# A change to a kernel

A Trainium2 kernel in raw Bass. Each change is traced through the code before it is run; then its result is given, and at the end why.

## The inputs

From the reference program:

~~~python
D_MODEL = 1024
BATCH = 1
SEQ = 256
DEPTH = 2
LRU_WIDTH = D_MODEL // 2
LRU_HEADS = 8
LRU_HEAD_DIM = LRU_WIDTH // LRU_HEADS
CONV_WIDTH = 4
LRU_C = 8.0
RWKV_WIDTH = D_MODEL // 2
RWKV_HEAD_DIM = 64
RWKV_HEADS = RWKV_WIDTH // RWKV_HEAD_DIM
DECAY_LORA = 64
AAA_LORA = 64
GATE_LORA = 128
RWKV_IN = 3 * RWKV_WIDTH + DECAY_LORA + AAA_LORA + GATE_LORA
EVEN_IN = 2 * LRU_WIDTH + RWKV_IN
GN_EPS = 64e-5
DIFF_HEAD_DIM = 64
DIFF_HEADS = D_MODEL // (2 * DIFF_HEAD_DIM)
DIFF_V_DIM = 2 * DIFF_HEAD_DIM
QKV_DIM = 2 * DIFF_HEADS * 2 * DIFF_HEAD_DIM + DIFF_HEADS * DIFF_V_DIM
ROPE_DIM = DIFF_HEAD_DIM // 4
ROPE_THETA = 500000.0
Q_BLOCK = 128
FFN_DIM = 2816
N_EXPERTS = 8
TOP_K = 2
EXPERT_DIM = 3584
RMS_EPS = 1e-6
F32 = jnp.float32
GRID_W = 64
CTX_LEN = 256
QBLK = 128
ROPE_THETA_2 = 10000.0
EPS = 1e-6
POOL_GROUPS = 4
POOL_CH = 64
POOL_DIM = POOL_GROUPS * POOL_CH
POOL_WINDOWS = (2, 4, 8, 16)
HEAD_DIM = 64
GQA_HEADS = 12
GQA_KV_HEADS = 4
MLA_HEADS = 8
MLA_V = 64
def setup_inputs(seed=0):
    out = dict(first_inputs(seed))
    for name, value in second_inputs(seed + 1).items():
        if name != "x":
            out[name + "_2"] = value
    return out
def setup_inputs(seed=0):
    import zlib
    import numpy as np
    out = dict(_drawn_inputs(seed))
    spreads = {}
    factors = {'e_gate_a_b': 8.0,
     'e_gate_x_b': 8.0,
     'e_k_k': 4.963,
     'e_k_a': 2.825,
     'e_gn_w': 3.714,
     'e_gn_b': 3.824,
     'o_k_norm': 3.162,
     'o_lambda_q1': 2.693,
     'o_subln': 3.998,
     'ctx_2': 3.295,
     'l0_ada_b_2': 4.057,
     'l0_norm_mix_2': 5.975,
     'l0_norm_ffn_2': 2.684,
     'l0_pool_scale_2': 5.824,
     'l0_q_gain_2': 8.0,
     'l0_k_gain_2': 8.0,
     'l1_ada_b_2': 4.533,
     'l1_norm_mix_2': 8.0,
     'l1_norm_ffn_2': 2.964,
     'l1_mla_q_a_gain_2': 8.0,
     'l1_mla_kv_a_gain_2': 8.0,
     'l1_mla_w_uq_2': 4.619,
     'l1_mla_q_gain_2': 8.0,
     'l1_mla_k_gain_2': 8.0,
     'l1_na_q_gain_2': 8.0,
     'l1_na_k_gain_2': 8.0,
     'l1_na_rpb_2': 40.765}
    for name, (base, spread) in spreads.items():
        noise = np.random.default_rng([zlib.crc32(name.encode()), seed]).standard_normal(out[name].shape)
        drawn = base * np.exp(spread * noise) if base else spread * noise
        out[name] = jnp.asarray(drawn.astype(out[name].dtype))
    for name, factor in factors.items():
        out[name] = (out[name] * factor).astype(out[name].dtype)
    return out
~~~

## The kernel

This version passes the check below. Parts that the changes do not touch are left out, as marked.

~~~python
import math
import numpy as np
import concourse.bass as bass
from concourse import mybir
from contextlib import ExitStack
P = 128
D = 1024
KD = D // P
T = 256
NT = T // P
F_FFN = 2816
N_EXP = 8
# ... lines 13 to 65 left out
CONSTS = [("ident", 128), ("headones", 128), ("ones", 128), ("mask4", 512), ("level", 6 * 128),
# ... lines 67 to 77 left out
def program(nc, x_in, ctx_in, pos_in, pack_in, const_in, band_in, bias_in, stream_in, out):
# ... lines 79 to 87 left out
    with ctx:
# ... lines 89 to 103 left out
        with nc.sbuf_tensor("arena", [P, ARENA], f32) as arena:
# ... lines 105 to 110 left out
        psum = ctx.enter_context(nc.psum_tensor("psum", [P, 8, 512], f32))
        sems = {}
        def sem(name):
            if name not in sems:
                sems[name] = ctx.enter_context(nc.semaphore(name))
            return sems[name]
# ... lines 117 to 137 left out
        ident = cst("ident")
# ... lines 139 to 252 left out
        def raw_turn_pe(pe):
            for j in range(NT):
                pe.wait_ge(sem("route_x"), j + 1)
                for c in range(KD):
                    ins = pe.transpose(raw_ps(c)[:, j * P:(j + 1) * P], x_tm[:, j, c * P:(c + 1) * P], ident)
# ... lines 258 to 290 left out
        def idle_pe(pe, n, bank=7, cols=512):
            for _ in range(n):
                pe.matmul(psum[:, bank, 0:cols], ident, cst("mask4")[:, 0:cols], start=True, stop=True)
        def norm_pe(pe, k, xn=xn, bank=0):
            pe.wait_ge(sem("norm_xn"), k + 1)
            for c in range(KD):
                for j in range(NT):
                    ins = pe.transpose(psum[:, bank + c // 2, (c % 2) * T + j * P:(c % 2) * T + j * P + P],
                                       xn[:, j, c * P:(c + 1) * P], ident)
# ... lines 300 to 641 left out
        def ada_tr_pe(pe, l):
            pe.wait_ge(sem("ada_rows"), l + 2)
            for c in range(COLS // P):
                ins = pe.transpose(psum[:, 6 + l, c * P:(c + 1) * P], ada_rows[l][:, c * P:(c + 1) * P], ident)
# ... lines 646 to 769 left out
        def head_rows_pe(pe):
            for c in range(4):
                ins = pe.matmul(psum[32 * c:32 * c + 32, 7, 0:P], cst("headones")[:, 0:P:4], ident, start=True, stop=True)
# ... lines 773 to 783 left out
        def cols_dve(dve):
            def S(ins, name="dve_step"):
                step(dve, ins, name)
# ... lines 787 to 800 left out
            for half in range(2):
                hr = slice(64 * half, 64 * half + 64)
                S(dve.tensor_copy(eye_c[hr], ident[hr, hr]))
# ... lines 804 to 822 left out
            def S(ins, name="dve_step"):
                step(dve, ins, name)
# ... lines 825 to 852 left out
            def S(ins, name="pool_step"):
                step(pool, ins, name)
# ... lines 855 to 897 left out
            def S(ins, name="dve_step"):
                step(dve, ins, name)
# ... lines 900 to 974 left out
        def rwkv_in_pe(pe):
# ... lines 976 to 987 left out
            idle_pe(pe, 2)
# ... lines 989 to 996 left out
            idle_pe(pe, 2)
# ... lines 998 to 1008 left out
        def rwkv_pairs_pe(pe, j):
# ... lines 1010 to 1012 left out
            for a in range(4):
                for c in range(4):
                    src = (ps[:, 8 + c, tk], Bm[:, c, tk], Km[:, c, tk], PR[:, c, j, 0, :])[a]
                    ins = pe.transpose(psum[:, a, c * P:(c + 1) * P], src, ident)
# ... lines 1017 to 1078 left out
                            pe.matmul(psum[rows, b, at], XT[rows, 4 * g + h, :], Yb[rows, 4 * g + h, :], start=True, stop=True)
                        ins = pe.matmul(psum[rows, b + 1, at], Yb[rows, 4 * g + h, :], XT[rows, 4 * g + h, :],
                                        start=True, stop=True)
                ins.then_inc(sem("inv_xy"), 1)
            for m in range(N_INV + 2):
                if m < N_INV:
                    products(m)
                if m >= 2:
                    updates(m - 2)
        def rwkv_uw_pe(pe, j):
            pe.wait_ge(sem("inv_x"), 4 + N_INV)
            b = 2 * j
            for h in range(8):
                pb, c = hd(h)
                for cc in range(2):
                    rows = chunk(cc)
                    pe.matmul(psum[pb:pb + 64, (b, 4 + j)[cc], c * CH:(c + 1) * CH], Pt[rows, j, h * 64:h * 64 + 64],
                              XT[rows, 8 * j + h, :], start=True, stop=True)
            for h in range(8):
                for cc in range(2):
                    rows = chunk(cc)
                    ins = pe.matmul(psum[rows, b + 1, yo(h):yo(h) + 64], XT[rows, 8 * j + h, :],
                                    GVb[rows, j, h * 64:h * 64 + 64], start=True, stop=True)
            ins.then_inc(sem("rw_uw"), 1)
        def rwkv_chunk_pe(pe, n):
            j, rows = n // 2, chunk(n % 2)
            pe.wait_ge(sem("rw_uwev"), NT)
            if n:
                pe.wait_ge(sem("seq_m"), n)
            for h in range(8):
                pb, c = hd(h)
                ins = pe.matmul(psum[rows, 4 + h % 2, c * 64:c * 64 + 64], WTb[pb:pb + 64, j, c, rows],
                                Ms[pb:pb + 64, c, :], start=True, stop=True)
            ins.then_inc(sem("seq_y"), 1)
            for h in range(8):
                pb, c = hd(h)
                hs = slice(h * 64, h * 64 + 64)
                pe.matmul(psum[pb:pb + 64, 1, c * 64:c * 64 + 64], Kt[rows, j, hs], Vt[rows, j, hs],
                          start=(c == 0), stop=False)
            if n:
                pe.wait_ge(sem("seq_ev"), n)
            for h in range(8):
                pb, c = hd(h)
                pe.matmul(psum[pb:pb + 64, 2 + h % 2, c * 64:c * 64 + 64], Ms[pb:pb + 64, c, :],
                          PR[pb:pb + 64, c, j, 1, rows], start=True, stop=True)
            pe.wait_ge(sem("seq_yv"), n + 1)
            for h in range(8):
                pb, c = hd(h)
                ins = pe.matmul(psum[pb:pb + 64, 1, c * 64:c * 64 + 64], Bt[rows, j, h * 64:h * 64 + 64],
                                Ysb[rows, yo(h):yo(h) + 64], start=False, stop=(c == 3))
            ins.then_inc(sem("seq_ms"), 1)
            for h in range(8):
                pb, c = hd(h)
                o = psum[pb:pb + 64, 0, c * 64:c * 64 + 64]
                pe.matmul(o, Vt[rows, j, h * 64:h * 64 + 64], Q4[rows, j, h, 3, :], start=True, stop=False)
# ... lines 1134 to 1139 stand in the diff
            for j in range(NT):
                rwkv_gv_pe(pe, j)
            inverse_pe(pe)
            for j in range(NT):
                rwkv_uw_pe(pe, j)
            for n in range(2 * NT):
                rwkv_chunk_pe(pe, n)
                ada_pe(pe, 0, ADA_SPLIT + 2 * n, ADA_SPLIT + 2 * n + 2)
        def rwkv_act(act):
            for j in range(NT):
                act.wait_ge(sem("rw_tm"), j + 1)
                act.wait_ge(sem("pool_out"), 1)
                for a in range(4):
                    ins = act.activation(tm4[a][:, j, :], psum[:, a, :], ACT.Copy)
                ins.then_inc(sem("rw_tmev"), 1)
            for j in range(NT):
                act.wait_ge(sem("rw_gv"), j + 1)
                act.activation(GVb[:, j, :], psum[:, j, :], ACT.Copy).then_inc(sem("rw_gvev"), 1)
            for m in range(N_INV):
                g = m % 4
                act.wait_ge(sem("inv_y"), 4 + m + 1)
                if m >= 4:
                    act.wait_ge(sem("inv_xy"), m - 3)
                act.activation(Yb[:, 4 * g:4 * g + 4, :], psum[:, m % 2, 0:256].rearrange("p (h t) -> p h t", h=4),
                               ACT.Copy).then_inc(sem("inv_yc"), 1)
            for j in range(NT):
                act.wait_ge(sem("rw_uw"), j + 1)
                for cc in range(2):
                    act.activation(WTb[:, j, :, chunk(cc)],
                                   psum[:, (2 * j, 4 + j)[cc], 0:256].rearrange("p (c t) -> p c t", c=4), ACT.Copy)
                act.activation(Ub[:, j, :], psum[:, 2 * j + 1, :], ACT.Copy).then_inc(sem("rw_uwev"), 1)
        def inverse_dve(dve):
            def S(ins, name="dve_step"):
                step(dve, ins, name)
            def level(l, g):
                j, hs = g // 2, slice(4 * (g % 2), 4 * (g % 2) + 4)
                lv = level_c[:, l, :].unsqueeze(1).to_broadcast([P, 4, CH])
                S(dve.tensor_tensor(AbT[:, 4 * g:4 * g + 4, :], Q4[:, j, hs, 0, :], lv, MUL), "inv_a")
            def four(b):
                return psum[:, b, 0:256].rearrange("p (h t) -> p h t", h=4)
            eye = eye_c.unsqueeze(1).to_broadcast([P, 4, CH])
            for g in range(4):
                gs = slice(4 * g, 4 * g + 4)
                level(0, g)
                S(dve.tensor_tensor(XT[:, gs, :], eye, AbT[:, gs, :], SUB))
            for g in range(4):
                gs = slice(4 * g, 4 * g + 4)
                dve.wait_ge(sem("inv_y"), g + 1)
                S(dve.tensor_tensor(X[:, gs, :], eye, four(g % 2), SUB), "inv_x")
                level(1, g)
            for m in range(N_INV):
                l, g = 1 + m // 4, m % 4
                gs = slice(4 * g, 4 * g + 4)
                if l < 5:
                    dve.wait_ge(sem("inv_y"), 4 + m + 1)
# ... lines 1195 to 1201 left out
            def S(ins, name="dve_step"):
                step(dve, ins, name)
# ... lines 1204 to 1263 left out
            def S(ins, name="dve_step"):
                step(dve, ins, name)
# ... lines 1266 to 1317 left out
            at = 0
            for s, w in enumerate(f["widths"]):
                for i in next_pieces(f, s):
                    piece_act(act, f, i)
                slot_used(act, f["n0"] + s)
                b, tiles = 4 * ((s + f["turn"]) % 2), f["tiles"][s]
                if s == 0:
                    act.wait_ge(sem("norm_xn"), 3)
                for j in range(tiles):
                    ins = act.activation(dst[:, j, at:at + w], psum[:, b + j, 0:w], ACT.Copy, scale=rstd_x[:, j:j + 1])
                ins.then_inc(sem(f["tag"] + "_ev"), 1)
                at += w
                for n in after.get(s, ()):
                    root_act(act, n)
        def split_proj_pe(pe, f):
            for s, w in enumerate(f["widths"]):
                if s >= 2:
                    pe.wait_ge(sem(f["tag"] + "_ev"), s - 1)
                for half in range(2):
                    if s == 0:
                        pe.wait_ge(sem("px_lo"), half + 1)
                    i = 2 * s + half
                    b = i % f["n"]
                    pe.wait_ge(sem("piece_lo"), f["piece0"] + i + 1)
                    for j in range(f["tiles"][s]):
                        dst = psum[:, 4 * ((s + f["turn"]) % 2) + j, 0:w]
                        for k in range(KD // 2):
                            hi, lo = f["hi"][:, b, k * w:(k + 1) * w], f["lo"][:, (b + 2) % f["n"], k * w:(k + 1) * w]
                            xh, xl = f["x"](half * (KD // 2) + k, j)
                            pe.matmul(dst, xh, hi, start=(i % 2 == 0 and k == 0), stop=False)
                            pe.matmul(dst, xh, lo, start=False, stop=False)
                            ins = pe.matmul(dst, xl, hi, start=False, stop=(half == 1 and k == KD // 2 - 1))
                    ins.then_inc(w_used[(f["n0"] + s) % RING] if half else sem("piece_mm"), 1)
        hn_ss = sm("hn_ss", 64)
        def head_norm_dve(dve, v, sq, groups, width, gain):
            ssq = hn_ss[:, 0:groups]
            step(dve, dve.tensor_tensor(sq, v, v, MUL), "dve_step")
            step(dve, dve.tensor_reduce(ssq, sq, AX.X, ADD), "dve_step")
            rstd = inverse_root_dve(dve, ssq, width)
            step(dve, dve.tensor_tensor(v, v, rstd.unsqueeze(2).to_broadcast([P, groups, width]), MUL), "dve_step")
            if gain is not None:
                step(dve, dve.tensor_tensor(v, v, gain.unsqueeze(1).to_broadcast([P, groups, width]), MUL), "dve_step")
        def rope_dve(dve, x1, x2, cos, sin, tmp, shape):
            a, b = tmp
            step(dve, dve.tensor_tensor(a, x1, sin, MUL), "dve_step")
            step(dve, dve.tensor_tensor(b, x2, sin, MUL), "dve_step")
            step(dve, dve.tensor_tensor(x1, x1, cos, MUL), "dve_step")
            step(dve, dve.tensor_tensor(x2, x2, cos, MUL), "dve_step")
            step(dve, dve.tensor_tensor(x1, x1, b, SUB), "dve_step")
            step(dve, dve.tensor_tensor(x2, x2, a, ADD), "dve_step")
        qkv = ar(6144, 6144, "p (j n) -> p j n", j=NT)
        dQT = ar(12288, 2048, "p (c t) -> p c t", c=8)
        dKT = ar(14336, 2048, "p (c t) -> p c t", c=8)
        dP = ar(16384, 1024, "p (u i k) -> p u i k", u=2, i=2)
        dA = ar(17408, 512, "p (u k) -> p u k", u=2)
        dAT = ar(17920, 512, "p (u b q) -> p u b q", u=2, b=2)
# ... lines 1374 to 1379 stand in the diff
        rp_a, rp_k, rp_r = sm("rp_a", 16), sm("rp_k", 16), sm("rp_r", 16)
        posf = sm("posf", 2)
        lam2, nlam = sm("lam2", 2), sm("nlam", 1)
        subg, subc = sm("subg", 128), sm("subc", 1)
        d_mx, d_rs, d_rc = sm("d_mx", 4), sm("d_rs", 4), sm("d_rc", 4)
        junk = sm("junk", 64)
        ADA_1 = 13
        N_QKV = QKV // COLS
        qkv_split = split_proj("qkv", "qkv", [COLS] * N_QKV, [NT] * N_QKV, 4, 12288, 18432,
                               lambda k, j: [x[:, k, j * P:(j + 1) * P] for x in (x_hi, x_lo)], E_PIECES, NB_FFN,
                               mm0=len(E_STEPS))
        dsq0 = ar(24576, 1024)
        o_split = split_out("o_out", hT, 10240, 17408, 6144, 8192, E_PIECES + 2 * N_QKV)
        def diff_cols_dve(dve):
            def S(ins, name="dve_step"):
                step(dve, ins, name)
            S(dve.tensor_copy(posf, pos_i[:, :]))
            for j in range(NT):
                S(dve.tensor_scalar(rp_a[:, 8 * j:8 * j + 8], cst("freq"), posf[:, j:j + 1], None, MUL))
            magic = 1.5 * 2.0 ** 23
            S(dve.tensor_scalar(rp_k, rp_a, 1.0 / (2.0 * math.pi), magic, MUL, ADD))
            S(dve.tensor_scalar(rp_k, rp_k, -magic, None, ADD))
            c1 = 6.28125
            c2 = float(np.float32(2.0 * math.pi - c1))
            c3 = 2.0 * math.pi - c1 - c2
            S(dve.scalar_tensor_tensor(rp_r, rp_k, -c1, rp_a, MUL, ADD))
            S(dve.scalar_tensor_tensor(rp_r, rp_k, -c2, rp_r, MUL, ADD))
            S(dve.scalar_tensor_tensor(rp_r, rp_k, -c3, rp_r, MUL, ADD))
            S(dve.tensor_scalar(rp_r, rp_r, 3.1415925, -3.1415925, MIN, MAX))
            S(dve.tensor_scalar(rp_a, rp_r, -1.0, None, MUL))
            S(dve.tensor_tensor(rp_a, rp_a, rp_r, MAX))
            S(dve.tensor_scalar(rp_a, rp_a, -1.0, math.pi / 2, MUL, ADD))
            for n, (a, b) in enumerate((("o_lambda_q1", "o_lambda_k1"), ("o_lambda_q2", "o_lambda_k2"))):
                S(dve.tensor_tensor_reduce(junk, mat(a), mat(b), 1.0, 0.0, MUL, ADD, lam2[:, n:n + 1]),
                  "df_cols" if n else "dve_step")
            S(dve.tensor_scalar(subg, mat("o_subln"), 1.0 - LAMBDA_INIT, None, MUL))
            route_tables_dve(dve)
            dve.wait_ge(sem("df_sin"), 1)
            S(dve.tensor_tensor(nlam, lam2[:, 1:2], lam2[:, 0:1], SUB))
            S(dve.tensor_scalar(nlam, nlam, -LAMBDA_INIT, None, ADD))
        def diff_cols_act(act):
            act.wait_ge(sem("df_cols"), 1)
            act.activation(rope_s, rp_r, ACT.Sin)
            act.activation(rope_c, rp_a, ACT.Sin)
            act.activation(lam2, lam2, ACT.Exp).then_inc(sem("df_sin"), 1)
        def diff_dve(dve):
            def S(ins, name="dve_step"):
                step(dve, ins, name)
            first_pieces_dve(dve, qkv_split, 1, 2)
            raw_root_dve(dve)
            first_pieces_dve(dve, qkv_split, 2, qkv_split["n"])
            diff_cols_dve(dve)
            ada_z_dve(dve, 1)
            for s in range(N_QKV):
                for i in next_pieces(qkv_split, s):
                    piece_dve(dve, qkv_split, i)
                if s in (2, 3, 5, 6):
                    part, j = s // 4, (s + 1) % 3 % 2
                    name = ("o_q_norm", "o_k_norm")[part]
                    dve.wait_ge(sem("qkv_ev"), s + 1)
                    v = qkv[:, j, part * D:(part + 1) * D].rearrange("p (g d) -> p g d", g=16)
                    head_norm_dve(dve, v, dsq0.rearrange("p (g d) -> p g d", g=16), 16, 64, mat(name))
                    cos, sin = [t[:, 8 * j:8 * j + 8].unsqueeze(1).to_broadcast([P, 16, 8]) for t in (rope_c, rope_s)]
                    tmp = [dsq0[:, 128 * i:128 * i + 128].rearrange("p (g d) -> p g d", g=16) for i in range(2)]
                    rope_dve(dve, v[:, :, 0:8], v[:, :, 8:16], cos, sin, tmp, None)
# ... lines 1445 to 1453 stand in the diff
                S(dve.tensor_reduce(d_mx[:, b:b + 2], psum[:, b:b + 2, 0:w], AX.X, MAX))
                S(dve.tensor_scalar(d_mx[:, b:b + 2], d_mx[:, b:b + 2], -0.125, None, MUL), "df_max")
            def difference(n):
                u, b, w = n % 2, 2 * (n % 2), P * (D_UNITS[n][0] + 1)
                dve.wait_ge(sem("df_exp"), n + 1)
                if n >= 2:
                    dve.wait_ge(sem("df_t"), n - 1)
                S(dve.reciprocal(d_rc[:, b:b + 2], d_rs[:, b:b + 2]))
                S(dve.tensor_scalar(d_rc[:, b + 1:b + 2], d_rc[:, b + 1:b + 2], nlam[:, 0:1], None, MUL))
                S(dve.tensor_scalar(dP[:, u, 1, 0:w], dP[:, u, 1, 0:w], d_rc[:, b + 1:b + 2], None, MUL))
                S(dve.scalar_tensor_tensor(dA[:, u, 0:w], dP[:, u, 0, 0:w], d_rc[:, b:b + 1], dP[:, u, 1, 0:w], MUL, ADD),
                  "df_attn")
            for n in range(N_DU + 1):
                if n < N_DU:
# ... lines 1468 to 1473 stand in the diff
                v = dO[:, j, :].rearrange("p (g d) -> p g d", g=8)
                S(dve.tensor_tensor(v, v, rstd[:, 8 * j:8 * j + 8].unsqueeze(2).to_broadcast([P, 8, P]), MUL), "df_on")
            dve.wait_ge(sem("mix_tr"), 1)
            S(dve.tensor_scalar(hT[:, 4:8, 0:T], psum[:, 2:4, :].rearrange("p b (c t) -> p (b c) t", c=2), subc, None, MUL),
              "mix_fm")
            out_split_dve(dve, o_split, lambda: ada_mods_dve(dve, 1))
        def diff_act(act):
            first_pieces_act(act, qkv_split, 0, 3)
            raw_hi_act(act, 2, lambda c: vec("o_ln_mix", c), x_hi)
            first_pieces_act(act, qkv_split, 3, qkv_split["n"])
            raw_squares_act(act)
            diff_cols_act(act)
            split_proj_act(act, qkv_split, qkv, {s: [16] for s in (2, 3, 5, 6)})
            act.wait_ge(sem("heads_tr"), 1)
            act.activation(dQT, psum[:, 0:4, :].rearrange("p b (c t) -> p (b c) t", c=2), ACT.Copy)\
               .then_inc(sem("q_fm"), 1)
            act.wait_ge(sem("heads_tr"), 2)
            act.activation(dKT[:, 4:8, :], psum[:, 6:8, :].rearrange("p b (c t) -> p (b c) t", c=2), ACT.Copy)\
               .then_inc(sem("q_fm"), 1)
            def exps(n):
                u, b, w = n % 2, 2 * (n % 2), P * (D_UNITS[n][0] + 1)
                act.wait_ge(sem("df_max"), n + 1)
                if n >= 2:
                    act.wait_ge(sem("df_attn"), n - 1)
                for i in range(2):
                    ins = act.activation(dP[:, u, i, 0:w], psum[:, b + i, 0:w], ACT.Exp, bias=d_mx[:, b + i:b + i + 1],
                                         scale=0.125, accum_out=d_rs[:, b + i:b + i + 1])
                ins.then_inc(sem("df_exp"), 1)
            def turned(n):
                u, nb = n % 2, D_UNITS[n][0] + 1
                act.wait_ge(sem("df_t"), n + 1)
                if n >= 2:
                    act.wait_ge(sem("df_pv"), n - 1)
                act.activation(dAT[:, u, 0:nb, :], psum[:, 4 + u, 0:nb * P].rearrange("p (b q) -> p b q", q=P), ACT.Copy)\
                   .then_inc(sem("df_tev"), 1)
            def out(n):
                j, h = D_UNITS[n]
                src = psum[:, 4 + n % 2, 2 * P:3 * P]
                act.wait_ge(sem("df_pv"), n + 1)
                act.activation(dsq[:, n, :], src, ACT.Square, accum_out=hn_ss[:, 8 * j + h:8 * j + h + 1])
                act.activation(dO[:, j, h * P:(h + 1) * P], src, ACT.Copy).then_inc(sem("df_o"), 1)
            for n in range(N_DU + 2):
                if n < N_DU:
                    exps(n)
                if n == N_DU:
                    act.activation(junk[:, 0:2], cst("freq")[:, 0:2], ACT.Sqrt)
                if 0 <= n - 1 < N_DU:
                    turned(n - 1)
                if 0 <= n - 2 < N_DU:
                    out(n - 2)
            root_act(act, 16)
            ada_rows_act(act, 1)
            act.wait_ge(sem("mix_tr"), 1)
            act.activation(hT[:, 0:4, 0:T], psum[:, 0:2, :].rearrange("p b (c t) -> p (b c) t", c=2), ACT.Copy, scale=subc)\
               .then_inc(sem("mix_fm_act"), 1)
            act.wait_ge(sem("mix_fm_act"), 1)
            out_split_act(act, o_split, ("mix_fm", 2))
        def diff_pe(pe):
            split_proj_pe(pe, qkv_split)
            for part in range(2):
                pe.wait_ge(sem("df_rope"), part + 1)
                pe.wait_ge(sem("qkv_ev"), N_QKV - 1 + part)
                for c in range(8):
                    for j in range(NT):
                        at = (c % 2) * T + j * P
# ... lines 1539 to 1550 stand in the diff
                    pb = 64 * i
                    pe.matmul(psum[:, b + i, 0:w], dQT[pb:pb + 64, h, j * P:(j + 1) * P], dKT[pb:pb + 64, h, 0:w],
                              start=True, stop=False)
                for i in range(2):
                    ins = pe.matmul(psum[:, b + i, w - P:w], ident, cst("causal"), start=False, stop=True)
                ins.then_inc(sem("df_s"), 1)
            def turn(n):
                (j, h), u = D_UNITS[n], n % 2
                if n >= 2:
                    pe.wait_ge(sem("df_o"), n - 1)
                pe.wait_ge(sem("df_attn"), n + 1)
                for b in range(j + 1):
                    ins = pe.transpose(psum[:, 4 + u, b * P:(b + 1) * P], dA[:, u, b * P:(b + 1) * P], ident)
                ins.then_inc(sem("df_t"), 1)
            def values(n):
                (j, h), u = D_UNITS[n], n % 2
                pe.wait_ge(sem("df_tev"), n + 1)
                for b in range(j + 1):
                    ins = pe.matmul(psum[:, 4 + u, 2 * P:3 * P], dAT[:, u, b, :],
                                    qkv[:, b, 2 * D + h * P:2 * D + (h + 1) * P], start=(b == 0), stop=(b == j))
                ins.then_inc(sem("df_pv"), 1)
# ... lines 1572 to 1579 stand in the diff
                    turn(n - 2)
                if 0 <= n - 3 < N_DU:
                    values(n - 3)
            ada_pe(pe, 1, ADA_1, ADA_SLOTS)
            for j in range(NT):
                pe.wait_ge(sem("df_on"), j + 1)
                for c in range(8):
                    at = (c % 2) * T + j * P
                    ins = pe.transpose(psum[:, c // 2, at:at + P], dO[:, j, c * P:(c + 1) * P], ident)
            ins.then_inc(sem("mix_tr"), 1)
            ada_tr_pe(pe, 1)
            pe.wait_ge(sem("mix_fm"), 2)
            pe.wait_ge(sem("mix_fm_act"), 1)
            out_split_pe(pe, o_split, None, {(1, 1, BY_BANK): lambda: route_turn_pe(pe, 0), (1, 1, 6): lambda: route_logits_pe(pe, 0)})
        logit = sm("logit", 17)
        top = sm("top", 16)
        topf = sm("topf", 4)
        gts = sm("gts", 4)
        oneh = sm("oneh", 8)
        over, rank = sm("over", 8), sm("rank", 8)
        topi = sb("topi", 16, u32)
        plan_i = ar(9888, 16).bitcast(i32)
        plan_f = sm("plan_f", 16)
        xe = ar(6144, KD * CAP, "p (k s) -> p k s", k=KD)
        pick = parts(7168, NT * CAP, "p (j s) -> p j s", j=NT)
        giveT = parts(7680, NT * CAP, "p (j t) -> p j t", j=NT)
        row_parts = parts(2048, 4096, "p (k t) -> p k t", k=KD)
        oute_hi = parts(7936, D, "p (h n) -> p h n", h=2)
        oute_lo = [row_parts[:, 2 * h:2 * h + 2, 0:T] for h in range(2)]
        gate_s, gate_t = sm("gate_s", 1), sm("gate_t", NT)
        NV = MAX_VISITS + 1
        tables = mat("gate_x")
        before = tables[:, 0:P]
        vsel, vpos, vwgt = [tables[:, P + 2 * NV * i:P + 2 * NV * (i + 1)] for i in range(3)]
        sel, pos, wgt = [t[:, 0:2 * N_EXP].rearrange("p (e j) -> p e j", j=NT) for t in (vsel, vpos, vwgt)]
        firsts = tables[:, 256:272].rearrange("p (j e) -> p j e", j=NT)
        gates, chosen = tables[:, 272:280], tables[:, 280:296]
        ss_rest, root_bias = sm("ss_rest", 1), sm("root_bias", 1)
        xe_hi, xe_lo = [parts(27648 + D * i, D, "p (k s) -> p k s", k=KD) for i in range(2)]
        AHEAD, POOL_LRU = 4, 3
        INDEX_AT, GATHER_AT = 6, 8
        x_rows = nc.dram_tensor("x_rows", (NT * P, D), f32).ap()
        slot_x = ar(0, D)
        token_of = tables[:, 296:300].rearrange("p (j n) -> p j n", j=NT)
        slot_rstd, slot_index = ar(9908, 1), ar(9910, 1).bitcast(i32)
        PAIRS = NB_EXP // 2
        wp_hi, wp_lo = [parts(O_SPLIT + i * 4 * D, 4 * D, "p (q n) -> p q n", q=1) for i in range(2)]
        e_silu, e_h = [ar(10240 + 2 * CAP * i, 2 * CAP) for i in range(2)]
        eh_hi, eh_lo = [parts(10752 + 2 * CAP * i, 2 * CAP, "p (b t) -> p b t", b=2) for i in range(2)]
        tot = ar(9856, 8)
        which = ar(10144, 24, "p (n e) -> p n e", e=N_EXP)
        which_tmp = ar(10168, 48, "p (n e) -> p n e", e=N_EXP)
        CTX_AT = 3
        def chunks_at(p):
            return [2 * (p - GATHER_AT), 2 * (p - GATHER_AT) + 1] if 0 <= p - GATHER_AT < KD // 2 else []
        def ctx_parts_at(p):
# ... lines 1636 to 1687 left out
        def moe_transpose_pe(pe, at, p, chunks=(), ctx_parts=(), index=False):
            pe.wait_ge(sem("moe_h32"), at[2] + 1)
            for h in range(2):
                ins = pe.transpose(psum[:, 7, h * P:(h + 1) * P], e_h[:, h * P:(h + 1) * P], ident)
            spare = [psum[:, 7, 2 * P:3 * P], psum[:, 7, 3 * P:4 * P]]
            if p in (1, 2):
                ins = pe.transpose(spare[0], pick[:, p - 1, :].bitcast(f32), ident)
# ... lines 1695 to 1702 left out
            for dst, k in zip(spare, chunks):
                ins = pe.transpose(dst, slot_x[:, k * P:(k + 1) * P], ident)
            for dst, (c, j) in zip(spare, ctx_parts):
                ins = pe.transpose(dst, xn[:, j, c * P:(c + 1) * P], ident)
# ... lines 1707 to 1719 left out
        def route_turn_pe(pe, j):
            pe.wait_ge(sem("route_x"), ROUTE_X + 1 + 2 * j)
            for c in range(KD):
                ins = pe.transpose(psum[:, 4 + c // 4, (c % 4) * P:(c % 4) * P + P], x_tm[:, j, c * P:(c + 1) * P], ident)
                if c % 4 == 3:
                    ins.then_inc(sem("norm_tr"), 1)
        def route_logits_pe(pe, j):
# ... lines 1727 to 1732 left out
            if j == 0:
                ins = pe.matmul(psum[:, 6, 2 * P:2 * P + 1], cst("iota"), ident[:, 0:1], start=True, stop=True)
            ins.then_inc(sem("moe_routed"), 1)
        def route_tables_dve(dve):
            def S(ins, name="dve_step"):
                step(dve, ins, name)
# ... lines 1739 to 1776 left out
            def S(ins, name="dve_step"):
                step(dve, ins, name)
# ... lines 1779 to 1788 left out
            def S(ins, name="dve_step"):
                step(dve, ins, name)
# ... lines 1791 to 1829 left out
        def moe_pe(pe):
            pe.sem_inc(sem("moe_dn"), AHEAD)
            def first_sum(j, hf):
                pe.matmul(psum[:, 2 * j + hf, :], ident, x_tm[:, j, hf * 512:(hf + 1) * 512], start=True, stop=False)
# ... lines 1834 to 1843 left out
            idle_pe(pe, 1, 5, 256)
# ... lines 1845 to 1847 left out
            idle_pe(pe, 1, 6)
# ... lines 1849 to 2038 left out
            def S(ins, name="pool_step"):
                step(pool, ins, name)
# ... lines 2041 to 2050 left out
            def S(ins, name="pool_step"):
                step(pool, ins, name)
# ... lines 2053 to 2067 left out
            def S(ins, name="pool_step"):
                step(pool, ins, name)
# ... lines 2070 to 2136 left out
        def spread_diag_dve(dve, layer, idx, cond, diag):
            d3 = diag.rearrange("p (c n) -> p c n", c=8)
            for c in range(8):
                ins = dve.tensor_scalar(d3[:, c, :], ident, mod[layer][:, 8 * idx + c, cond:cond + 1], None, MUL)
# ... lines 2141 to 2156 left out
        def attn_pe(pe, units, probs, pT, between={}):
# ... lines 2158 to 2166 left out
            def turn(n):
# ... lines 2168 to 2170 left out
                for i in range(2):
                    pe.wait_ge(sem("at_norm"), 2 * (u0 + n) + i + 1)
                    for c in range(units[n]["keys"] // P):
                        ins = pe.transpose(psum[:, 4 + 2 * b + i, c * P:(c + 1) * P], probs[:, b, i, c * P:(c + 1) * P],
                                           ident)
# ... lines 2176 to 2233 left out
            def S(ins, name="dve_step"):
                step(dve, ins, name)
# ... lines 2236 to 2322 left out
        def l0_unit_pe(pe, u):
            q, cond = L0_UNITS[u]
            pe.wait_ge(sem("l0_x_lo"), 1 if cond else 3)
            if q >= 2:
                pe.wait_ge(sem("l0_ev"), L0_UNITS.index((q - 2, cond)) + 1)
            xh, xl = l0_x[cond]
            for half in range(2):
                i = 2 * q + half
                pe.wait_ge(sem("piece_lo"), L0_PIECE0 + i + 1)
                for j in range(NT):
                    dst = psum[:, l0_bank(q, cond) + j, 0:COLS]
                    tk = slice(j * P, (j + 1) * P)
                    for k in range(KD // 2):
                        kk = half * (KD // 2) + k
                        hi, lo = [t[:, i % 4, k * COLS:(k + 1) * COLS] for t in (l0_hi, l0_lo)]
                        pe.matmul(dst, xh[:, kk, tk], hi, start=(kk == 0), stop=False)
                        pe.matmul(dst, xh[:, kk, tk], lo, start=False, stop=False)
                        ins = pe.matmul(dst, xl[:, kk, tk], hi, start=False, stop=(kk == KD - 1))
            if cond:
                ins.then_inc(sem("l0_pj"), 1)
            else:
                ins.then_inc(w_used[l0_slot(q) % RING], 1)
        def l0_ev_act(act, u):
            q, cond = L0_UNITS[u]
            if cond:
                act.wait_ge(sem("l0_pj"), q + 1)
            else:
                slot_used(act, l0_slot(q))
            b, at = l0_bank(q, cond), L0_ORDER[q] * COLS
            act.activation(g_in[:, 2 * cond:2 * cond + 2, at:at + COLS], psum[:, b:b + 2, 0:COLS], ACT.Copy)\
               .then_inc(sem("l0_ev"), 1)
        def l0_turn_pe(pe, chunks, name):
            for c in chunks:
                for j in range(4):
                    ins = pe.transpose(psum[:, c, j * P:(j + 1) * P], g_in[:, j, T + c * P:T + (c + 1) * P], ident)
            if name:
                ins.then_inc(sem(name), 1)
        def pool_pe(pe, m):
            for g in range(4):
                pb = 64 * (g % 2)
                for i in range(NT):
                    ins = pe.matmul(psum[pb:pb + 64, m, (g // 2) * T:(g // 2) * T + T],
                                    g_in[:, 2 * m + i, 64 * g:64 * g + 64], band[:, g, i, :],
                                    start=(i == 0), stop=(i == NT - 1))
            ins.then_inc(sem("pool_d"), 1)
        def l0_pe(pe):
            for u in range(len(L0_UNITS)):
                l0_unit_pe(pe, u)
                if u == 0:
                    norm_pe(pe, 4, l0_xn)
            pe.wait_ge(sem("l0_heads"), 3)
            pe.wait_ge(sem("l0_ev"), 6)
            l0_turn_pe(pe, (1, 6, 7), None)
            pe.wait_ge(sem("l0_ev"), 8)
            l0_turn_pe(pe, (2, 3, 4, 5), "heads_tr")
            pe.wait_ge(sem("band_in"), 16)
# ... lines 2379 to 2385 stand in the diff
            ins.then_inc(sem("l0_q0"), 1)
            pe.wait_ge(sem("pool_dev"), 1)
            def pooled():
                for m in range(2):
                    for c in range(2):
                        ins = pe.matmul(psum[:, 6 + m, c * T:c * T + T], mat("pool_w")[:, c * P:(c + 1) * P],
                                        dT[:, m, c, :], start=True, stop=True)
                ins.then_inc(sem("pool_y"), 1)
            def pooled_out():
                pe.wait_ge(sem("q_fm"), 5)
                pe.wait_ge(sem("pool_yev"), 1)
            attn_pe(pe, l0_units(), g_probs, g_pT, between={1: pooled, 2: lambda: pe.wait_ge(sem("q_fm"), 4), 3: pooled_out})
            pe.wait_ge(sem("at_o"), at_n["pe"])
            def part(k, j, hf):
                dst, cols = psum[:, 2 * j + hf, :], slice(hf * 512, hf * 512 + 512)
                if k < G_PLAIN:
                    return pe.matmul(dst, mixT[k][:, j * P:(j + 1) * P], g_weights(slot_of, k)[:, cols],
                                     start=(k == 0), stop=False)
                xh, xl = g_xh(k)[:, j // 2, (j % 2) * P:(j % 2) * P + P], g_mix(k)[:, j * P:(j + 1) * P]
                hi, lo = g_hi(k)[:, cols], g_weights(r_slot, k)[:, cols]
                pe.matmul(dst, xh, hi, start=False, stop=False)
                pe.matmul(dst, xh, lo, start=False, stop=False)
                return pe.matmul(dst, xl, hi, start=False, stop=(k == KD - 1))
            def rows(ks, j, hf):
                for k in ks:
                    ins = part(k, j, hf)
                return ins
            ctx_banks = [(j, hf) for j in (2, 3) for hf in range(2)]
            slot_ready(pe, n_out)
            for k in range(4):
                if k >= G_PLAIN:
                    pe.wait_ge(sem("piece_lo"), G_PIECE0 + k - G_PLAIN + 1)
                for j, hf in ctx_banks:
                    part(k, j, hf)
            spread_pe(pe, 0, gdiag, 0)
            pe.wait_ge(sem("piece_lo"), G_PIECE0 + KD - G_PLAIN)
            for j, hf in ctx_banks:
                ins = rows(range(4, KD), j, hf)
                if hf:
                    ins.then_inc(sem("out_tile"), 1)
                if (j, hf) == (2, 1):
                    spread_pe(pe, 1, gdiag, 2)
            pe.wait_ge(sem("spread_ev"), 1)
            for hf in range(2):
                ins = rows(range(KD), 0, hf)
            ins.then_inc(sem("out_tile"), 1)
            norm_pe(pe, 5, bank=4)
            pe.wait_ge(sem("spread_ev"), 2)
            rows(range(KD), 1, 0).then_inc(sem("out_tile"), 1)
            for n, ks in enumerate((range(0, 3), range(3, 6), range(6, 8))):
                rows(ks, 1, 1).then_inc(w_used[(n_out + n) % RING], 1)
        G_PLAIN = 2
        G_PIECE0 = L0_PIECE0 + 8
        n_out = FIRST["l0_out"]
        r_slot = [r_ring[:, r * SLOT:(r + 1) * SLOT] for r in range(RING)]
        MIX_AT = (25600, 26112, 26624, 27136, 6144, 6656, 7680, 8192)
# ... lines 2442 to 2464 left out
        def l0_act(act):
# ... lines 2466 to 2495 left out
            act.wait_ge(sem("heads_tr"), 3)
            act.activation(gQT[:, 1:6, :], psum[:, 1:6, :], ACT.Copy).then_inc(sem("q_fm"), 1)
            act.wait_ge(sem("pool_d"), 2)
            act.activation(dT.rearrange("p m c t -> p m (c t)"), psum[:, 0:2, :], ACT.Copy).then_inc(sem("pool_dev"), 1)
            act.wait_ge(sem("l0_q0"), 1)
            act.activation(gQT[:, 0, :], psum[:, 5, :], ACT.Copy).then_inc(sem("q_fm"), 1)
            def pooled_out():
# ... lines 2503 to 2506 left out
                ins.then_inc(sem("q_fm"), 1)
# ... lines 2508 to 2510 left out
            def S(ins, name="dve_step"):
                step(dve, ins, name)
# ... lines 2513 to 2528 left out
        def l0_dve(dve):
            def S(ins, name="dve_step"):
                step(dve, ins, name)
# ... lines 2532 to 2545 left out
            dve.wait_ge(sem("heads_tr"), 3)
            S(dve.tensor_copy(gKT, psum[:, 6:8, :]), "k_fm")
# ... lines 2548 to 2597 left out
        def last_turn_pe(pe, j):
            pe.wait_ge(sem("norm_xn"), 8 + j)
            for c in range(KD):
                ins = pe.transpose(last_ps(j, c), last_rows[:, j, c * P:(c + 1) * P], ident)
                if c % 4 == 3 or j and c % 2:
                    ins.then_inc(sem("norm_tr"), 1)
        def last_ffn_pe(pe):
            last_turn_pe(pe, 0)
            idle_pe(pe, 3, 2)
            last_turn_pe(pe, 1)
            idle_pe(pe, 1, 2)
# ... lines 2609 to 2712 left out
        def pair_pe(pe):
            pe.wait_ge(sem("x_lo"), 2)
            for i in range(N_PAIR):
# ... lines 2716 to 2720 left out
                if turn:
# ... lines 2722 to 2725 left out
                    for j in range(NT):
                        ins = pe.transpose(psum[:, 6 + c % 2, j * P:(j + 1) * P], turned_rows(n, j, c), ident)
# ... lines 2728 to 2934 left out
        def l1_pe(pe):
# ... lines 2936 to 2945 left out
            for c in range(2):
                for j in range(4):
                    ins = pe.transpose(psum[:, 2 + c, j * P:(j + 1) * P],
                                       m_in[:, j, C_CKV + c * P:C_CKV + (c + 1) * P], ident)
            ins.then_inc(sem("heads_tr"), 1)
# ... lines 2951 to 2960 left out
            for c in range(3):
                for j in range(NT):
                    at = (c % 2) * T + j * P
                    ins = pe.transpose(psum[:, 2 + c // 2, at:at + P], m_in[:, j, C_CQ + c * P:C_CQ + (c + 1) * P], ident)
            ins.then_inc(sem("heads_tr"), 1)
# ... lines 2966 to 2978 left out
            def keys(h0):
                for h in range(h0, h0 + 4):
                    for j in range(4):
                        ins = pe.transpose(psum[0:96, 4 + h - h0, j * P:(j + 1) * P], mk[:, j, 96 * h:96 * h + 96], ident)
                ins.then_inc(sem("heads_tr"), 1)
# ... lines 2984 to 2990 left out
            for h in range(8):
                for j in range(NT):
                    at = (h % 2) * T + j * P
                    ins = pe.transpose(psum[0:96, h // 2, at:at + P], mq[:, j, 96 * h:96 * h + 96], ident)
            ins.then_inc(sem("heads_tr"), 1)
# ... lines 2996 to 2998 left out
            for c in range(4):
                for j in range(NT):
                    at = (c % 2) * T + j * P
                    ins = pe.transpose(psum[:, 2 + c // 2, at:at + P], m_in[:, j, C_NQ + c * P:C_NQ + (c + 1) * P], ident)
            ins.then_inc(sem("heads_tr"), 1)
            def na_keys():
                pe.wait_ge(sem("l1_dve"), L1_NK)
                pe.wait_ge(sem("l1_act"), L1_FM + 3)
                for c in range(4):
                    for j in range(4):
                        ins = pe.transpose(psum[:, 4 + c, j * P:(j + 1) * P], m_in[:, j, C_NK + c * P:C_NK + (c + 1) * P],
                                           ident)
                ins.then_inc(sem("heads_tr"), 1)
# ... lines 3012 to 3062 left out
            act.wait_ge(sem("heads_tr"), L1_FM0 + 3)
            act.activation(mkT[0:96, 0:4, :], psum[0:96, 4:8, :], ACT.Copy).then_inc(sem("l1_act"), 1)
            root_act(act, 16)
            act.wait_ge(sem("heads_tr"), L1_FM0 + 4)
            act.activation(mqT[0:96], psum[0:96, 0:4, :].rearrange("p b (h t) -> p (b h) t", h=2), ACT.Copy,
                           scale=96.0 ** -0.5).then_inc(sem("l1_act"), 1)
            act.wait_ge(sem("heads_tr"), L1_FM0 + 5)
# ... lines 3070 to 3072 left out
                act.wait_ge(sem("heads_tr"), L1_FM0 + 7)
# ... lines 3074 to 3078 left out
            def S(ins, name="dve_step"):
                step(dve, ins, name)
# ... lines 3081 to 3088 left out
            def S(ins, name="dve_step"):
                step(dve, ins, name)
# ... lines 3091 to 3123 left out
            dve.wait_ge(sem("heads_tr"), L1_FM0 + 1)
# ... lines 3125 to 3135 left out
            dve.wait_ge(sem("heads_tr"), L1_FM0 + 2)
# ... lines 3137 to 3156 left out
            dve.wait_ge(sem("heads_tr"), L1_FM0 + 6)
# ... lines 3158 to 3231 left out
        def _(pe):
# ... lines 3233 to 3245 left out
            idle_pe(pe, 6)
            ffn_pe(pe, 0, "e_ffn")
            raw_turn_pe(pe)
            idle_pe(pe, 2, 2)
# ... lines 3250 to 3334 left out
def constants():
# ... lines 3336 to 3341 left out
    put("ident", s == t)
# ... lines 3343 to 3466 left out
~~~

## The check

Each version is built for the chip and then run in the instruction-level simulator with its race detector on. The run must end, and the outputs must be finite and agree with the reference within bounds. A version can fail by a data race, a semaphore race, a deadlock, NaN or inf, wrong values, a read of memory that it has not written, or a refusal by the build. The simulator fills memory that was never written with NaN and refuses most reads of bytes that still belong to an earlier tile.

## Change 1, to the kernel above

~~~diff
--- before.py
+++ after.py
@@ -1134,6 +1134,7 @@
                 ins = pe.matmul(o, Ysb[rows, yo(h):yo(h) + 64], Q4[rows, j, h, 1, :], start=False, stop=True)
             ins.then_inc(sem("seq_o"), 1)
         def rwkv_pe(pe):
+            idle_pe(pe, 2)
             pe.wait_ge(sem("rw_dve"), RW_FM)
             for j in range(NT):
                 rwkv_pairs_pe(pe, j)
@@ -1374,6 +1375,7 @@
         dsq = ar(18432, 2048, "p (n d) -> p n d", d=P)
         D_UNITS = [(j, h) for j in range(NT) for h in range(8)]
         N_DU = len(D_UNITS)
+        SUB_AT = 8
         dO = ar(22528, 2048, "p (j n) -> p j n", j=NT)
         pos_i = sb("pos_i", NT, i32)
         rope_c, rope_s = sm("rope_c", 16), sm("rope_s", 16)
@@ -1445,9 +1447,8 @@
                     if j:
                         dve.sem_inc(sem("df_rope"), 1)
             dve.wait_ge(sem("heads_tr"), 2)
-            S(dve.tensor_copy(dKT[:, 0:4, :], psum[:, 4:6, :].rearrange("p b (c t) -> p (b c) t", c=2)), "k_fm")
-            dve.wait_ge(sem("df_sub"), 1)
-            S(dve.tensor_copy(subc, psum[:, 6, 0:1]))
+            for b in range(2):
+                S(dve.tensor_copy(dKT[:, 2 * b:2 * b + 2, :], psum[:, 4 + b, :].rearrange("p (c t) -> p c t", c=2)), "k_fm")
             def maxima(n):
                 b, w = 2 * (n % 2), P * (D_UNITS[n][0] + 1)
                 dve.wait_ge(sem("df_s"), n + 1)
@@ -1468,6 +1469,9 @@
                     maxima(n)
                 if n:
                     difference(n - 1)
+                if n == SUB_AT:
+                    dve.wait_ge(sem("df_sub"), 1)
+                    S(dve.tensor_copy(subc, psum[:, 6, 0:1]))
             dve.wait_ge(sem("df_o"), N_DU)
             rstd = inverse_root_dve(dve, hn_ss[:, 0:16], 128)
             for j in range(NT):
@@ -1539,12 +1543,14 @@
                         ins = pe.transpose(psum[:, 4 * part + c // 2, at:at + P],
                                            qkv[:, j, part * D + c * P:part * D + (c + 1) * P], ident)
                 ins.then_inc(sem("heads_tr"), 1)
-            pe.wait_ge(sem("q_fm"), 2)
-            pe.wait_ge(sem("k_fm"), 1)
-            pe.transpose(psum[:, 6, 0:P], subg, ident).then_inc(sem("df_sub"), 1)
+            pe.wait_ge(sem("q_fm"), 1)
             def scores(n):
                 (j, h), b = D_UNITS[n], 2 * (n % 2)
                 w = P * (j + 1)
+                if h < 4:
+                    pe.wait_ge(sem("k_fm"), 1 + h // 2)
+                else:
+                    pe.wait_ge(sem("q_fm"), 2)
                 if n >= 2:
                     pe.wait_ge(sem("df_exp"), n - 1)
                 for i in range(2):
@@ -1572,8 +1578,12 @@
             for n in range(N_DU + 3):
                 if n < N_DU:
                     scores(n)
+                if n == 0:
+                    pe.wait_ge(sem("q_fm"), 2)
                 if n < ADA_1:
                     ada_pe(pe, 1, n, n + 1)
+                if n == SUB_AT - 2:
+                    pe.transpose(psum[:, 6, 0:P], subg, ident).then_inc(sem("df_sub"), 1)
                 if n == N_DU:
                     idle_pe(pe, 1, 6)
                 if 0 <= n - 2 < N_DU:
@@ -2379,7 +2389,7 @@
             pool_pe(pe, 0)
             pe.wait_ge(sem("q_fm"), 3)
             pool_pe(pe, 1)
-            pe.wait_ge(sem("k_fm"), 2)
+            pe.wait_ge(sem("k_fm"), 3)
             pe.wait_ge(sem("l0_heads"), 4)
             for j in range(4):
                 ins = pe.transpose(psum[:, 5, j * P:(j + 1) * P], g_in[:, j, T:T + P], ident)
~~~

### Trace

1. The hunks, in order.
 - `rwkv_pe`: `idle_pe(pe, 2)` is put before `pe.wait_ge(sem("rw_dve"), RW_FM)`. It gives two matmuls into PSUM bank 7, 512 columns, reading `ident` and `mask4`.
 - A constant, `SUB_AT = 8`.
 - `diff_dve`: the copy of banks 4 and 5 into `dKT[:, 0:4, :]` becomes two copies, one bank each, each named `"k_fm"`. The wait on `df_sub` and the `subc` copy from bank 6 leave this place.
 - The DVE unit loop: the `df_sub` wait and `subc` copy come at n = 8.
 - `diff_pe`: the waits before the loop shrink to `q_fm` >= 1, and the `subg` transpose into bank 6 leaves. `scores` gains waits by head.
 - The PE unit loop: a `q_fm` >= 2 wait after `scores(0)`, and the `subg` transpose at n = 6.
 - `l0_pe`: the `k_fm` wait goes from 2 to 3.

2. Shapes of the split copy. For b = 0 the destination is `dKT[:, 0:2, :]`, 2 x 256 per partition, and the source is bank 4 with 512 columns seen as c = 2, t = 256. For b = 1 it is `dKT[:, 2:4, :]` from bank 5. The transposes put chunk c of part 1 in bank 4 + c // 2 at column (c % 2) * 256, so chunks 0 and 1 are in bank 4, and 2 and 3 in bank 5. The layout matches the old single copy. Fp32 PSUM to SBUF is legal on the Vector engine.

3. Are the operands of every `scores` call landed? `dQT` is whole at `q_fm` = 1, which also means that banks 0 to 3 have been read. Head h reads `dKT[pb:pb + 64, h, 0:w]`. Heads 0 and 1 wait for `k_fm` 1, chunks 0 and 1. Heads 2 and 3 wait for `k_fm` 2, chunks 2 and 3. Heads 4 to 7 wait for `q_fm` 2, the ACT copy into `dKT[:, 4:8, :]`. For j = 1 the counts are already reached. The waits cover each read.

4. Banks of the early scores. `scores(0)` writes banks 0 and 1 and `scores(1)` banks 2 and 3, emptied by the `dQT` copy. Meanwhile DVE may read bank 5 and ACT banks 6 and 7; these are different banks, so no collision arises.
 `turn(0)`, at n = 2, writes bank 4. It follows `scores(2)`, which waited for `k_fm` >= 2, and its own `df_attn` wait follows both copies on DVE. `turn(1)` into bank 5 is later still.

5. `ada_pe(pe, 1, n, n + 1)`: its body is left out, but `ada_tr_pe` uses bank 6 + l, bank 7 for l = 1. Could it overwrite bank 6 or 7 while ACT still reads them? At n = 0 the line `pe.wait_ge(sem("q_fm"), 2)` stands before it, after ACT's copy of banks 6 and 7. The old second wait, `k_fm` 1, protected banks 4 and 5 here; `ada_pe` for n = 0 would run with `k_fm` >= 1 from `scores(0)`, so only bank 5 might still be in use. Nothing printed puts `ada_pe` in bank 5, and `turn` uses banks 4 and 5 throughout the same loop.

6. The moved transpose. At n = SUB_AT - 2 = 6, PE writes `psum[:, 6, 0:P]` from `subg`. `subg` is written in `diff_cols_dve`, before either `k_fm` step in DVE order; PE has waited for `k_fm` 2 by then, so the data are ordered. Bank 6 was emptied by ACT before `q_fm` 2, waited for at n = 0.
 Does an `ada_pe` between n = 6 and the DVE read touch bank 6? In the earlier form, too, `ada_pe` ran right after the transpose with no PE wait on the `subc` copy. Unit 0's copy and `ada_pe` were then unordered, so use of bank 6 would already have been a conflict that the check reports; bank 7 agrees with `ada_tr_pe`.

7. DVE at n = 8: after `maxima(8)` and `difference(7)` it waits for `df_sub` 1. Can it block? `difference(7)` needs `df_exp` 8, from `exps(7)`, from `maxima(7)`, from `scores(7)` on PE at n = 7, past the transpose at n = 6. So the increment is already issued. In the other direction, PE at n = 6 waits for `df_exp` 5 in `scores(6)`, then `turn(4)` for `df_attn` 5, which DVE gives at its n = 5. No cycle forms.
 At the ends: PE's first `scores` need only `k_fm` 1, which precedes DVE's `maxima(0)` wait on `df_s`. The last trips, n = 16 on DVE and 16 to 18 on PE, keep their old waits.

8. Next writer of bank 6: `idle_pe(pe, 1, 6)` at n = 16. Is it after the `subc` read? At n = 15, `turn(13)` waited for `df_attn` >= 14, which `difference(13)` gives at DVE n = 14, after the n = 8 copy and its step. Engine order plus that wait closes the pair. ACT reads banks 4 and 5 in `turned` and `out`, so bank 6 has no other reader.

9. Consumers of `subc`: DVE's `tensor_scalar` after `mix_tr`, and ACT's `scale=subc` after the same wait. `mix_tr` needs `df_on`, posted by DVE after the loop. `subc` is written well before.

10. Semaphore totals. `k_fm` used to be 1 after the differential layer and 2 after `l0_dve`'s copy `S(dve.tensor_copy(gKT, psum[:, 6:8, :]), "k_fm")`. It now goes 2, then 3, and `l0_pe` waits for 3. With the old 2 it would have passed early; the edit keeps it. Another `k_fm` waiter in the left-out lines cannot be excluded. `q_fm` counts are unchanged: 1, 2, then 3 on.

11. The added `idle_pe(pe, 2)` in `rwkv_pe`. It writes `psum[:, 7, 0:512]` with no wait in front. Its operands are loaded constants, and each matmul has `start=True`, clearing only bank 7's bits.
 Does someone still read bank 7? `rwkv_in_pe` already runs `idle_pe(pe, 2)` twice in bank 7, so bank 7 is scratch for at least part of that stage. `head_rows_pe` writes bank 7 as well, for a reader in the left-out lines. Within `rwkv_pe`, the printed `rwkv_uw_pe` and `rwkv_chunk_pe` use banks 0 to 5, and `ada_pe` for l = 0 points to bank 6. Whether the lines after the second idle in `rwkv_in_pe` use bank 7 is left out. If they did, an evacuation still running under `rw_dve` would collide with this write. Nothing printed shows such a use.

12. Weighing. The attention hunks are consistent: each new early read has its own wait, bank 6 has ordered writer, reader and next writer, and `k_fm` was recounted. The riskiest new access is the unguarded bank 7 write before `rw_dve`; the two idles in the same bank inside `rwkv_in_pe` speak for its being free, without proving it. Should it fail, a data race there comes first. The forecast is that the version passes.

Verdict before the run: it passes the check (chance of passing: 77 in 100).

### Result

The version passed the check. It also gave the right result on a Trainium2 chip.

## Why change 1 passed

A near version failed with a data race:

~~~text
RaceCondition: Single-core race (core 0)
READ(arena) without proper synchronization with prior op WRITE(arena) which is DVE instruction #1809, but this READ is only synchronized with DVE instructions through #1808.
Prior Instruction I-17246 : DVE TensorCopy wait:S[heads_tr]>=3 out=[dt.float32@arena_set+2048:[[29805, 128], [1, 1024]]] in=[dt.float32@psum_set+3072:[[4096, 128], [1, 1024]]]  update:S[k_fm]++1
[cut]
~~~

From that version to this one:

~~~diff
--- before.py
+++ after.py
@@ -2390,5 +2390,5 @@
             pe.wait_ge(sem("q_fm"), 3)
             pool_pe(pe, 1)
-            pe.wait_ge(sem("k_fm"), 2)
+            pe.wait_ge(sem("k_fm"), 3)
             pe.wait_ge(sem("l0_heads"), 4)
             for j in range(4):
~~~

`k_fm` is never cleared in the printed code, so each `wait_ge` on it is a total over all earlier increments. The split copy in `diff_dve` makes two increments where there was one. The later `S(dve.tensor_copy(gKT, psum[:, 6:8, :]), "k_fm")` in `l0_dve` is therefore the third, and `pe.wait_ge(sem("k_fm"), 3)` in `l0_pe` keeps PE behind it.

The near version left that wait at 2. The two differential copies had already met it, so it no longer ordered PE after the `gKT` copy. The message names that copy: a DVE TensorCopy waiting for `heads_tr` >= 3, reading PSUM from element 3072 (6 x 512, the start of bank 6), 1024 elements, with `update:S[k_fm]++1`. A later arena read was synchronized only through DVE #1808, and the copy is #1809. The reading instruction is cut; likely it is a PE matmul in `attn_pe` that takes `gKT`. In the kernel before the change, one increment plus this copy made 2, so the old wait was enough.

The rule comes from the code's counts and the message: a threshold must include the increment of the write being guarded, or another increment that can come only after that write has completed, such as that of a later compute instruction of its engine.

The new waits in `scores` guard the `dKT` chunks; the run passed in the simulator and gave the right result on the chip.

The trace in hindsight. Step 10 decided it: it counted `k_fm` as two, then three, and said that with the old 2 the wait "would have passed early", which the near version's race confirms. Steps 2 and 3 tie chunks 0 to 3 to banks 4 and 5 and to `k_fm` 1 and 2. The recount of step 7 holds: `scores(6)` needs `df_exp` 5, `turn(4)` needs `df_attn` 5, and the `subg` transpose precedes `scores(7)`.

Steps 5, 6 and 8 rested on `ada_pe`, whose body is left out; step 11 rested on the left-out lines of `rwkv_in_pe` for bank 7; step 10 left open another `k_fm` waiter. The pass settles these doubts for the simulator, and the chip run gave the right result.

To carry over. When one copy that increments a cumulative semaphore is split into two, recount every later wait on that semaphore, including those in other layers. An old threshold can be met before the write it guarded.
